# A change to a kernel

A Trainium2 kernel in raw Bass. Each change is traced through the code before it is run; then its result is given, and at the end why.

## The inputs

From the reference program:

~~~python
D_MODEL = 2048
BATCH = 1
SEQ = 256
DEPTH = 1
HEAD_DIM = 64
N_MIX_HEADS = D_MODEL // HEAD_DIM
A_HEADS = 3 * N_MIX_HEADS // 8
B_GROUPS = N_MIX_HEADS // 4
C_HEADS = N_MIX_HEADS - A_HEADS - B_GROUPS
A_WIDTH = A_HEADS * HEAD_DIM
B_WIDTH = B_GROUPS * HEAD_DIM
C_WIDTH = C_HEADS * HEAD_DIM
D_MIX = A_WIDTH + B_WIDTH + C_WIDTH
DILATED_PATTERNS = ((128, 1), (512, 4), (2048, 16))
BLOCK = 128
REL_BUCKETS = 32
REL_MAX_DISTANCE = 2048
CHUNK = 128
W_LORA = 64
A_LORA = 64
G_LORA = 256
C_LORA = W_LORA + A_LORA + G_LORA
C_IN_COLS = 3 * C_WIDTH + C_LORA
RWKV_GN_EPS = 64e-5
MEM_TOKENS = 256
MEM_HEADS = 4
MEM_HEAD_DIM = 128
MEM_INNER = MEM_HEADS * MEM_HEAD_DIM
D_FF = 5632
CONV_WIDTH = 3
IN_COLS = 3 * A_WIDTH + 2 * B_WIDTH + C_IN_COLS
NORM_EPS = 1e-6
NEG_INF = -1e30
DEPTH_2 = 2
HEAD_DIM_2 = 128
WINDOW = 128
RMS_EPS = 1e-6
NEG_INF_2 = -1e30
SWA_HEADS = 8
SWA_KV_HEADS = 2
SWA_WIDTH = SWA_HEADS * HEAD_DIM_2
SWA_KV_WIDTH = SWA_KV_HEADS * HEAD_DIM_2
def setup_inputs(seed=0):
    out = dict(first_inputs(seed))
    for name, value in second_inputs(seed + 1).items():
        if name != "x":
            out[name + "_2"] = value
    return out
def setup_inputs(seed=0):
    import zlib
    import numpy as np
    out = dict(_drawn_inputs(seed))
    spreads = {}
    factors = {'rwkv_a0': 3.366,
     'rwkv_k_k': 8.0,
     'rwkv_ln_bias': 8.0,
     'ffn_conv_b': 7.701,
     'norm_g_2': 8.0,
     'swa_sink_2': 8.0,
     'mla_q_norm_2': 8.0,
     'mla_w_uq_2': 3.237,
     'mla_kv_norm_2': 8.0,
     'diff_lambda_2': 2.766,
     'diff_subln_2': 8.0,
     'final_norm_2': 2.865}
    for name, (base, spread) in spreads.items():
        noise = np.random.default_rng([zlib.crc32(name.encode()), seed]).standard_normal(out[name].shape)
        drawn = base * np.exp(spread * noise) if base else spread * noise
        out[name] = jnp.asarray(drawn.astype(out[name].dtype))
    for name, factor in factors.items():
        out[name] = (out[name] * factor).astype(out[name].dtype)
    return out
~~~

## The kernel

This version passes the check below. Parts that the changes do not touch are left out, as marked.

~~~python
from contextlib import ExitStack
import math
import numpy as np
import concourse.bass as bass
from concourse import mybir
F32 = mybir.dt.float32
F32R = mybir.dt.float32r
I32 = mybir.dt.int32
ALU = mybir.AluOpType
ACT = mybir.ActivationFunctionType
AX = mybir.AxisListType
P = 128
S = 256
TB = S // P
D = 2048
KB = D // P
HD = 64
A_H, B_G, C_H = 12, 8, 12
A_W, B_W, C_W = A_H * HD, B_G * HD, C_H * HD
# ... lines 20 to 28 left out
LAYERS = 2
# ... lines 30 to 53 left out
        self.pe1, self.act1, self.dve1, self.pool1 = chain.n
    def __getitem__(self, name):
        return self.value[name]
class Stage:
# ... lines 58 to 60 left out
        self.n_cols, self.units, self.kb, self.n = n_cols, units, kb, kb * n_cols
# ... lines 62 to 68 left out
    def unit(self, g):
        return self.U + self.units * g
    def parity(self, g):
# ... lines 72 to 88 left out
def lanes_of(n_lanes, lengths):
    left, jobs, nxt = [0] * n_lanes, [[] for _ in range(n_lanes)], 0
# ... lines 91 to 99 left out
def hybrid_two_blocks(nc, I, out):
    with ExitStack() as ctx:
# ... lines 102 to 107 left out
        h_hi, h_lo = h_both[:, 0], h_both[:, 1]
# ... lines 109 to 111 left out
        w_hi = sb("w_hi", [P, 2, 2048], F32R)
        w_lo = sb("w_lo", [P, 2, 2048], F32R)
# ... lines 114 to 116 left out
        arena = sb("arena", [P, ARENA])
# ... lines 118 to 125 left out
        PS = ctx.enter_context(nc.psum_tensor("PS", [P, 8, 512], F32))
# ... lines 127 to 134 left out
        def sp_(at, *dims):
            return view(spare, at, dims)
        def rw(at, *dims):
            return view(raw_flat, at, dims)
        def ar(at, *dims):
            return view(arena, at, dims)
        def sd(at, *dims):
            return view(side, at, dims)
# ... lines 143 to 153 left out
        CAT = 12032
# ... lines 155 to 179 left out
        hi_made, lo_made, unit_used, act_evac, dve_evac, squared, gained = (
# ... lines 181 to 214 left out
        ST2 = []
        for layer in range(LAYERS):
# ... lines 217 to 225 left out
        class Group:
            def __init__(self, st, c, i=None):
                self.st, self.c, self.i = st, c, i
                self.parity = st.parity(c)
                if st.wide is not None:
                    self.bank = st.wide_bank(c)
                self.first = st.unit(c)
                self.g = self.plus(2, c)
            def plus(self, by, k):
                return k if self.i is None else self.i * by + k
            def unit(self, k):
                return self.plus(2 * self.st.units, self.first + k)
            def slot_filled(self, j):
                return self.plus(8 * self.st.units, 16 * ((self.first + j) // 4 + 1))
            def number(self, k):
                return self.plus(2, self.st.G + self.c + k)
        def end_of(st):
            return Group(st, st.groups - 1)
        def load_units(sp, q, first=0, end=None):
            st = q.st
            for j in range(first, end or st.units):
                slot = (q.first + j) % 4
# ... lines 248 to 254 left out
                sp.dma_start(dst, src).then_inc(landed[slot], 16)
# ... lines 256 to 258 left out
        def split_hi(act, q, j):
            st, slot = q.st, (q.first + j) % 4
            if st is ST_UP:
                act.wait_ge(right_landed[slot], q.plus(32, 16 * (q.c + 1)))
            act.wait_ge(landed[slot], q.slot_filled(j))
            if q.first + j >= 2:
                act.wait_ge(unit_used, q.unit(j - 1))
            act.activation(w_hi[:, slot % 2, :st.n], raw[:, slot, :st.n], ACT.Copy).then_inc(hi_made, 1)
        def split_lo(dve, q, j):
            st, slot = q.st, (q.first + j) % 4
            dve.wait_ge(hi_made, q.unit(j + 1))
            dve.tensor_tensor(w_lo[:, slot % 2, :st.n], raw[:, slot, :st.n], w_hi[:, slot % 2, :st.n].bitcast(F32),
                              ALU.subtract).then_inc(lo_made, 1)
        def evac_scalar(act, q):
            act.wait_ge(unit_used, q.unit(q.st.units))
            q.st.scalar_evac(act, q)
        def evac_vector(dve, q):
            dve.wait_ge(unit_used, q.unit(q.st.units))
            q.st.vector_evac(dve, q)
        def group_scalar(act, q, before=None, made=0):
# ... lines 279 to 289 left out
        def group_vector(dve, q, before=None, made=0, between=iter(())):
# ... lines 291 to 321 left out
        def products_scalar(act, st, before=None, made=0, more=False, opening=None, ahead=None, ends=True):
# ... lines 323 to 329 left out
        def products_vector(dve, st, before=None, made=0, more=False, opening=None, ahead=None, scale=iter(())):
# ... lines 331 to 341 left out
        def three_pass(pe, ps, l_hi, l_lo, r_hi, r_lo, start, stop, skip=False):
            pe.matmul(ps, l_hi, r_hi, start=start, stop=False, skip_group_check=skip)
            pe.matmul(ps, l_hi, r_lo, start=False, stop=False, skip_group_check=skip)
            return pe.matmul(ps, l_lo, r_hi, start=False, stop=stop, skip_group_check=skip)
        def multiply(pe, q, j, row=None, ready=None):
            st, bank, slot = q.st, (2 * q.parity, 2 * q.parity + 1), (q.first + j) % 2
            if j == 0 and st.G + q.c >= 2:
                late = 0 if st.wide == 0 and q.c == 0 and q.i is None else -1
                pe.wait_ge(act_evac, q.number(late))
                pe.wait_ge(dve_evac, q.number(late))
            pe.wait_ge(lo_made, q.unit(j + 1))
            if ready:
                ready()
            wh = w_hi[:, slot, :st.n].rearrange("p (k n) -> p k n", k=st.kb)
            wl = w_lo[:, slot, :st.n].rearrange("p (k n) -> p k n", k=st.kb)
            end = st.units * st.kb - 1
            last = None
            if st.tok:
                c0, n = st.tok
                at_once = bool(st.ch)
                for t in range(TB):
                    for k in range(st.kb):
                        kk = j * st.kb + k
                        o = PS[:, bank[1], t * n:(t + 1) * n] if at_once else PS[:, bank[t], :n]
                        hi, lo = st.left(kk) if st.left else (h_hi[:, kk, :], h_lo[:, kk, :])
# ... lines 367 to 371 left out
            if st.wide is not None:
                c0, n = st.ch
                for c in range(n // P):
# ... lines 375 to 380 left out
                    for k in range(st.kb):
                        kk = j * st.kb + k
                        pe.matmul(sums, wh[:, k, cs], h_both[:, :, kk, :], start=kk == 0, stop=False, skip_group_check=True)
                    for k in range(st.kb):
                        kk = j * st.kb + k
                        last = pe.matmul(sums[:, 0, :], wl[:, k, cs], h_hi[:, kk, :], start=False, stop=kk == end,
                                         skip_group_check=True)
            elif st.ch:
                c0, n = st.ch
                for c in range(n // P):
                    for k in range(st.kb):
                        kk = j * st.kb + k
                        o = PS[:, bank[c // 2], (c % 2) * S:(c % 2 + 1) * S]
                        cs = slice(c0 + c * P, c0 + (c + 1) * P)
# ... lines 395 to 400 stand in the diff
            for g in range(1 if opening else 0, st.groups):
                for j in range(st.units):
                    multiply(pe, Group(st, g), j, row if g == 1 and j == 0 else None)
                    yield
        def size(ap):
            return int(np.prod(ap.shape[1:]))
        def plain_evac(st, dst_a, dst_b):
            def scalar(act, q):
                d = dst_a(q.g)
                act.activation(d, PS[:, 2 * q.parity, :size(d)], ACT.Copy).then_inc(act_evac, 1)
            def vector(dve, q):
                d = dst_b(q.g)
                dve.tensor_copy(d, PS[:, 2 * q.parity + 1, :size(d)]).then_inc(dve_evac, 1)
            st.scalar_evac, st.vector_evac = scalar, vector
        def scaled_evac(st, dst_a, dst_b, scale):
            def scalar(act, q):
                d = dst_a(q.g)
                act.wait_ge(scale.pool, scale["rstd"])
                act.activation(d, PS[:, 2 * q.parity, :size(d)], ACT.Copy, scale=scale.rstd[:, 0:1]).then_inc(act_evac, 1)
            def vector(dve, q):
                d = dst_b(q.g)
                dve.wait_ge(scale.pool, scale["rstd"])
                dve.tensor_scalar(d, PS[:, 2 * q.parity + 1, :size(d)], scale.rstd[:, 1:2], None, ALU.mult)\
                   .then_inc(dve_evac, 1)
            st.scalar_evac, st.vector_evac = scalar, vector
        def scaled_to_channels(st, at, blk0, scale):
            def half(g, b):
                return blocks_in(arena[:, bass.ds(g * 1024 + (at + blk0 * S + 512 * b), 512)], 2)
            def scalar(act, q):
                act.activation(half(q.g, 0), blocks_in(PS[:, 2 * q.parity, :], 2), ACT.Copy).then_inc(act_evac, 1)
            def vector(dve, q):
# ... lines 432 to 434 left out
                dve.wait_ge(act_evac, q.number(1))
                dve.tensor_tensor(half(q.g, 0), half(q.g, 0), row, ALU.mult).then_inc(dve_evac, 1)
# ... lines 437 to 447 left out
        def scaled_wide_evac(st, dst, scale):
# ... lines 449 to 451 left out
            def scalar(act, q):
                act.activation(blocks_in(dst(q.g), n), wide_sums(q, 0, 0, n), ACT.Copy).then_inc(act_evac, 1)
            def vector(dve, q):
                d = blocks_in(dst(q.g), n)
                dve.wait_ge(act_evac, q.number(1))
# ... lines 457 to 459 left out
                dve.tensor_tensor(d, d, scale.row.unsqueeze(1).to_broadcast([P, n, S]), ALU.mult).then_inc(dve_evac, 1)
            st.scalar_evac, st.vector_evac = scalar, vector
        def wide_evac(st, dst):
            n = st.ch[1] // P
            def scalar(act, q):
                act.activation(blocks_in(dst(q.g), n), wide_sums(q, 0, 0, n), ACT.Copy).then_inc(act_evac, 1)
            def vector(dve, q):
                d = blocks_in(dst(q.g), n)
                dve.wait_ge(act_evac, q.number(1))
                dve.tensor_tensor(d, d, wide_sums(q, 1, 0, n), ALU.add).then_inc(dve_evac, 1)
# ... lines 470 to 476 left out
        def bc_scalar(act, q):
            act.activation(ar(Z_C, 512), PS[:, 2 * q.parity, :], ACT.Copy).then_inc(act_evac, 1)
        def bc_vector(dve, q):
            dve.tensor_copy(z_b[:, :, 768:1024], PS[:, 2 * q.parity + 1, :].rearrange("p (t n) -> p t n", t=TB))\
               .then_inc(dve_evac, 1)
# ... lines 482 to 484 left out
        def vb_scalar(act, q):
            bank = PS[:, 2 * q.parity, :]
            act.activation(z_v[:, 0, 512:768], bank[:, 0:256], ACT.Copy)
            act.activation(z_b[:, 0, 0:256], bank[:, 256:512], ACT.Copy).then_inc(act_evac, 1)
        def vb_vector(dve, q):
            bank = PS[:, 2 * q.parity + 1, :]
            dve.tensor_copy(z_v[:, 1, 512:768], bank[:, 0:256])
            dve.tensor_copy(z_b[:, 1, 0:256], bank[:, 256:512]).then_inc(dve_evac, 1)
# ... lines 493 to 497 left out
        def sandwich(st, ssq4, sums0):
# ... lines 499 to 502 left out
            def scalar(act, q):
                bank = PS[:, 2 * q.parity, :]
                act.activation(chunk(squares, 0, q.g), bank, ACT.Square, accum_out=ssq4[:, 0, bass.ds(q.g, 1)])
                act.activation(chunk(cat, 0, q.g), bank, ACT.Copy).then_inc(act_evac, 1)
            def vector(dve, q):
                bank = PS[:, 2 * q.parity + 1, :]
                dve.tensor_tensor(chunk(y, 1, q.g), bank, ga(q.g), ALU.mult)
                dve.tensor_copy(chunk(cat, 1, q.g), bank).then_inc(dve_evac, 1)
            def scalar_end(act, q):
                act.wait_ge(dve_evac, q.number(1))
                act.activation(chunk(squares, 1, q.g), chunk(cat, 1, q.g), ACT.Square,
                               accum_out=ssq4[:, 1, bass.ds(q.g, 1)]).then_inc(squared, 1)
            def vector_end(dve, q):
                dve.wait_ge(act_evac, q.number(1))
                dve.tensor_tensor(chunk(y, 0, q.g), chunk(cat, 0, q.g), ga(q.g), ALU.mult).then_inc(gained, 1)
            def scalar_last(act, q):
                act.wait_ge(first_rows, st.early)
                scalar(act, q)
                act.wait_ge(unit_used, q.unit(q.st.units))
# ... lines 522 to 525 left out
            def vector_rest(dve):
                q = end_of(st)
                dve.tensor_tensor(chunk(y, 1, q.g), PS[:, 2 * q.parity + 1, :], ga(q.g), ALU.mult).then_inc(dve_evac, 1)
                dve.wait_ge(dve_evac, q.number(1))
            st.scalar_evac, st.vector_evac, st.scalar_end, st.vector_end = scalar, vector, scalar_end, vector_end
            st.scalar_last, st.vector_last, st.vector_rest = scalar_last, vector_last, vector_rest
        def sandwich_in_place(st, ssq4, sums0):
# ... lines 533 to 536 left out
            def scalar(act, q):
                bank = PS[:, 2 * q.parity, :]
                act.activation(chunk(0, q.g), bank, ACT.Copy)
                act.activation(ar(FF_JUNK, 512), bank, ACT.Square, accum_out=ssq4[:, 0, bass.ds(q.g, 1)])\
                   .then_inc(act_evac, 1)
# ... lines 542 to 638 left out
        def quarters_ready(add):
            def ready(pe, k):
                if k % 4 == 0:
                    pe.wait_ge(add.dve, add[f"x{k // 4}"])
# ... lines 643 to 717 left out
        def turn_pair_tensor(pe, j, n, block, ready=None):
# ... lines 719 to 723 left out
            for k in (2 * n, 2 * n + 1):
                for t in range(TB):
                    at = ((k % 2) * 2 + t) * P
# ... lines 727 to 749 left out
        def opening_tensor(pe, st, j, block, ready=None):
# ... lines 751 to 759 left out
        def opening_scalar(act, st, j, gain=None, rows=iter(()), made=1):
# ... lines 761 to 772 left out
        def opening_vector(dve, st, j, gain=None, rows=iter(()), made=1):
# ... lines 774 to 785 left out
        def unscaled_opening_scalar(act, st, j, gain, squares=iter(()), made=1):
# ... lines 787 to 803 left out
        def unscaled_opening_vector(dve, st, j, gain, quarters=iter(()), made=1):
# ... lines 805 to 819 left out
        def rows_ready(nj):
            def ready(pe, k):
                if k in (0, 4, 8):
                    pe.wait_ge(nj.act, nj[f"a{k // 4}"])
                    pe.wait_ge(nj.dve, nj[f"b{k // 4}"])
# ... lines 825 to 829 left out
        def add_vector(dve, j, ssq, y=y):
# ... lines 831 to 844 left out
        def prepare_tensor(pe):
# ... lines 846 to 849 left out
            for n in range(CB // 2):
# ... lines 851 to 854 left out
                for k in range(2):
                    for t_ in range(TB):
                        at = (t_ * 2 + k) * P
# ... lines 858 to 875 left out
        def prepare_vector(dve):
            for n, k0 in enumerate(SHIFTS):
                diff, z = ar(CAT + (A_W + B_W) * (n % 2), 3, S), zc[:, k0:k0 + 3, :]
# ... lines 879 to 1037 left out
        def lane_of(name, banks, mem, mats, rr, sa, s1, solve, le):
            at_, first = mem
            return dict(name=name, chain=Chain(new, name), banks=banks, mats=mats, kk=at_(first, S), a=at_(first + S, S),
                        bt=at_(first + 2 * S, S), R=rr[0](rr[1], 2, P), SA=sa[0](sa[1], 2, P), S1=s1[0](s1[1], P),
                        X=solve[0](solve[1], 4, P), XT=solve[0](solve[1] + 512, 4, P),
                        U=solve[0](solve[1] + 1024, 4, P), L=le[0](le[1], S), E=le[0](le[1] + S, S),
# ... lines 1044 to 1072 left out
        def own(bank, c=0):
# ... lines 1074 to 1076 left out
        def block_views(j):
            lane, b = j.lane, j.b
            U = lane["U"]
            return (lane, *lane["banks"], zc[:, b, :], zc[:, CB + b, :], U[:, 0:2, :].rearrange("p i t -> p (i t)"),
                    U[:, 2:4, :].rearrange("p i t -> p (i t)"), slice(b * P, (b + 1) * P))
        def recur_tensor(pe, j):
            lane, A, B, r, k, u0, u1, bs = block_views(j)
            mats, X, XT, U, a, kk, bt = (lane[n] for n in ("mats", "X", "XT", "U", "a", "kk", "bt"))
# ... lines 1085 to 1189 left out
        def recur_scalar(act, j):
            lane, A, B, r, k, u0, u1, bs = block_views(j)
            XT, a, kk, bt, L, E = (lane[n] for n in ("XT", "a", "kk", "bt", "L", "E"))
# ... lines 1193 to 1248 left out
        def recur_vector(dve, j):
            lane, A, B, r, k, u0, u1, bs = block_views(j)
            mats, X, XT, U, a, kk, L, E = (lane[n] for n in ("mats", "X", "XT", "U", "a", "kk", "L", "E"))
# ... lines 1252 to 1351 left out
        def finish_tensor(pe, j, made, bank, at=0):
# ... lines 1353 to 1374 left out
        def finish_vector(dve, j, made, bank, mean, var, sq, vb_, at0=0, gates_made=None):
# ... lines 1376 to 1440 left out
        a_norm.kind, a_norm.lane, a_norm.ssq, a_norm.rstd = "norm", head_lanes[1], col(2), col(2)
# ... lines 1442 to 1519 left out
        def put_aside(dve, j):
# ... lines 1521 to 1524 left out
            for t_ in range(TB):
                at = t_ * P + (h % 2) * HD
# ... lines 1527 to 1532 left out
        def attention_norm_scalar(act, j):
# ... lines 1534 to 1536 left out
            act.activation(attention_junk(0), cat[:, 0, 0:A_W], ACT.Square, accum_out=j.ssq[:, 0:1]).then_inc(j.act, 1)
# ... lines 1538 to 1572 left out
        def rounds(n):
            for _ in range(n):
                yield
# ... lines 1576 to 1591 left out
                yield from finish_tensor(pe, j, j.made, j.lane["bank"])
# ... lines 1593 to 1621 left out
        ZT, ZTOK = 0, 4608
# ... lines 1623 to 1625 left out
        W_UQ, W_UKV, DIST, DISTM = 16128, 18432, 20480, 20992
        SINK, LAM, SUBLN, TRIG, INV, POS = 21504, 21512, 21768, 21896, 22024, 22056
        AV, AG, CQ, CKV, KR, BG, CV, CG = 0, 256, 1280, 1664, 1920, 1984, 2496, 3008
        def heads(lanes, n, name, pairs, scale, v, put, put_steps, bias=None, sink=None, put_act=""):
            jobs = []
# ... lines 1631 to 1639 left out
        LANE_BANKS = (2, 3, 0, 1, 4, 5, 6, 7)
        lanes = [dict(chain=Chain(new, f"lane{n}", ("pe", "act", "dve")), bank=LANE_BANKS[n], s=sp_(1024 * n, 512), p=sp_(1024 * n + 512, 512), nm=col(2),
# ... lines 1642 to 1645 left out
        local_lanes = [dict(chain=Chain(new, f"local{n}", ("pe", "act", "dve")), bank=4 + n, s=local_room(n)[0], p=local_room(n)[1], nm=col(2),
                            den=col(2), ex=col(2)) for n in range(4)]
        def on_lanes(jobs, picks, waits, lanes=lanes):
            per_lane = []
            for lane, picked in zip(lanes, picks):
                made = []
                for n, i in enumerate(picked):
                    job = jobs[i]
                    j = Steps(lane["chain"], pe=job["pe"], act=job["act"], dve=job["dve"])
                    j.job, j.lane, j.starts = job, lane, waits if n == 0 else None
                    job["steps"] = j
                    made.append(j)
                per_lane.append(made)
            return per_lane
        def head_tensor(pe, j):
            job, bank, s_, p_ = j.job, j.lane["bank"], j.lane["s"], j.lane["p"]
            if j.starts:
                j.starts(pe)
            else:
# ... lines 1665 to 1672 stand in the diff
                                     stop=m == len(job["pairs"]) - 1)
            last.then_inc(j.pe, 1)
            yield
            yield
            pe.wait_ge(j.act, j["exp1"])
            for kb in range(TB):
                for t_ in range(TB):
                    last = pe.transpose(PS[:, bank, (kb * TB + t_) * P:(kb * TB + t_ + 1) * P],
                                        p_[:, t_ * S + kb * P:t_ * S + (kb + 1) * P], ident[:, :])
# ... lines 1682 to 1685 left out
            for t_ in range(TB):
                for kb in range(TB):
                    last = pe.matmul(PS[:, bank, t_ * P:(t_ + 1) * P], s_[:, (kb * TB + t_) * P:(kb * TB + t_ + 1) * P],
                                     job["v"][:, kb, :], start=kb == 0, stop=kb == TB - 1)
# ... lines 1690 to 1842 left out
        def mem_starts(pe):
            pe.wait_ge(act_evac, ST_MEM_Q.G1)
            pe.wait_ge(dve_evac, ST_MEM_Q.G1)
# ... lines 1846 to 1853 left out
        def up_scalar(act, q):
            if q.c >= 2:
                act.wait_ge(gated_made, q.plus(2, q.c - 1))
            act.activation(rows_up[:, q.parity, :, :], wide_sums(q, 0), ACT.Copy).then_inc(act_evac, 1)
        up_scale = []
        def up_vector(dve, q):
            scale, = up_scale
            dve.wait_ge(act_evac, q.number(1))
# ... lines 1862 to 1865 left out
            dve.tensor_tensor(up, up, scale.row.unsqueeze(1).to_broadcast([P, 4, S]), ALU.mult).then_inc(dve_evac, 1)
        def conv_scalar(act, q):
            act.wait_ge(dve_evac, q.number(1))
# ... lines 1869 to 1885 left out
        def gate_scalar(act, q):
            act.wait_ge(taps, q.plus(4, 2 * q.c + 2))
            act.activation(conv[:, q.parity, 0:2, :], conv[:, q.parity, 0:2, :], ACT.Gelu_apprx_tanh).then_inc(gelu_made, 1)
        def gate_vector(dve, q):
            dve.wait_ge(gelu_made, q.plus(2, q.c + 1))
            dve.tensor_tensor(act_ff[:, bass.ds(q.g * (2 * S), 2 * S)],
                              conv[:, q.parity, 0:2, :].rearrange("p c n -> p (c n)"),
                              conv[:, q.parity, 2:4, :].rearrange("p c n -> p (c n)"), ALU.mult).then_inc(gated_made, 1)
# ... lines 1894 to 1945 left out
        def down_first_scalar(act):
            before = end_of(ST_UP)
            for j in range(ST_DOWN.units):
                act.wait_ge(gated_made, 2 * j + 2)
                if j == FF_EARLY // 4:
                    act.wait_ge(unit_used, ST_UP.U1)
                act.activation(down_hi(j), gated_blocks(j), ACT.Copy).then_inc(ff_hi, 1)
                split_hi(act, Group(ST_DOWN, 0), j)
# ... lines 1954 to 1960 left out
        def down_first_vector(dve):
            before = end_of(ST_UP)
            for j in range(ST_DOWN.units):
# ... lines 1964 to 1966 left out
                split_lo(dve, Group(ST_DOWN, 0), j)
                if j == 1:
                    evac_vector(dve, before)
                elif j == 2:
                    conv_vector(dve, before)
                elif j == 3:
                    gate_vector(dve, before)
                yield
        w_uq, w_ukv = ar(W_UQ, 3, 768), ar(W_UKV, 2, 1024)
# ... lines 1976 to 1984 stand in the diff
        places = Steps(Chain(new, "places"), pool="d0 d1", act="abs sin",
                       dve="dist far dist_far pos a0 a1 cos k0 k1 k2 r0 r1 over add0 under add1 clip")
        pos_f = col(TB)
        d_i = arena[:, DISTM:DISTM + TB * S].bitcast(I32)
        k_i = arena[:, POS:POS + 128].bitcast(I32)
        k_f = arena[:, POS + 128:POS + 256]
        turns = ar(TRIG, 128)
        def places_vector(dve):
# ... lines 1993 to 2011 left out
            dve.tensor_scalar(k_f, turns, 1 / (2 * math.pi), None, ALU.mult).then_inc(places.dve, 1)
# ... lines 2013 to 2025 left out
            dve.tensor_scalar(k_f, turns, math.pi, -2 * math.pi, ALU.is_gt, ALU.mult).then_inc(places.dve, 1)
            dve.wait_ge(places.dve, places["over"])
            dve.tensor_tensor(turns, turns, k_f, ALU.add).then_inc(places.dve, 1)
            dve.wait_ge(places.dve, places["add0"])
            dve.tensor_scalar(k_f, turns, -math.pi, 2 * math.pi, ALU.is_lt, ALU.mult).then_inc(places.dve, 1)
            dve.wait_ge(places.dve, places["under"])
            dve.tensor_tensor(turns, turns, k_f, ALU.add).then_inc(places.dve, 1)
            dve.wait_ge(places.dve, places["add1"])
            dve.tensor_scalar(turns, turns, 3.1415925, -3.1415925, ALU.min, ALU.max).then_inc(places.dve, 1)
            yield
            yield
        def places_scalar(act):
# ... lines 2038 to 2046 left out
            act.activation(turns, turns, ACT.Sin).then_inc(places.act, 1)
# ... lines 2048 to 2053 left out
        def kv_evac(st, scale):
            def scalar(act, q):
# ... lines 2056 to 2059 left out
                last.then_inc(act_evac, 1)
            def vector(dve, q):
                dve.wait_ge(scale.dve, scale["row"])
                dve.tensor_tensor(ar(ZT + 8 * S, 2, S), blocks_in(PS[:, 2 * q.parity, :], 2),
                                  scale.row.unsqueeze(1).to_broadcast([P, 2, S]), ALU.mult).then_inc(dve_evac, 1)
            st.scalar_evac, st.vector_evac = scalar, vector
        def out2_scalar(act, q):
            act.activation(y2[:, bass.ds(q.g * 512, 512)], PS[:, 2 * q.parity, :], ACT.Copy).then_inc(act_evac, 1)
        def out2_vector(dve, q):
            xs = x[:, 1, bass.ds(q.g * 512, 512)]
            dve.tensor_tensor(xs, xs, PS[:, 2 * q.parity + 1, :], ALU.add).then_inc(dve_evac, 1)
        def out2_vector_end(dve, q):
            dve.wait_ge(act_evac, q.number(1))
# ... lines 2073 to 2077 left out
        def out2_vector_last(dve, q):
            out2_vector_end(dve, q)
            dve.wait_ge(unit_used, q.unit(q.st.units))
# ... lines 2081 to 2084 left out
        def squares_of(layer):
            def scalar_end(act, q):
# ... lines 2087 to 2089 left out
                for t in (0, 1) if q.c == q.st.groups - 1 else (1, 0):
                    if t:
                        act.wait_ge(dve_evac, q.number(1))
# ... lines 2093 to 2099 left out
        for layer, st in enumerate(ST2):
# ... lines 2101 to 2117 left out
        L2 = []
        for layer in range(LAYERS):
            L2.append(dict(
# ... lines 2121 to 2125 left out
                diff=Steps(diff_chain, act="silu", pool="cg0 cg1 rstd", dve="mean n00 n01 n10 n11"),
# ... lines 2127 to 2204 left out
        def ranks_scalar(act, layer):
# ... lines 2206 to 2208 left out
            for (c0, nb, gname, dst), n in zip(RANKS, "qk"):
                wd = nb * P
                if n == "q":
                    act.wait_ge(act_evac, ST2[layer]["tok_end"].G1)
                    act.wait_ge(places.act, places["sin"])
                    for js in L2[layer]["local"][2:]:
                        act.wait_ge(js[-1].pe, js[-1]["mixed"])
                act.activation(ar(QR, wd), ztok[:, 0, c0:c0 + wd], ACT.Square,
                               accum_out=L2[layer][n + "ss"][:, 0:1]).then_inc(r.act, 1)
# ... lines 2218 to 2230 left out
            for blk in range(3):
# ... lines 2232 to 2234 left out
                act.activation(ar(QRT + blk * S, S), PS[:, turn_bank(b), 0:S], ACT.Copy).then_inc(r.act, 1)
        def ranks_vector(dve, layer):
            r = L2[layer]["ranks"]
            yield
            for (c0, nb, gname, dst), n in zip(RANKS, "qk"):
                wd, ss, rs = nb * P, L2[layer][n + "ss"], L2[layer][n + "rs"]
                if n == "q":
                    dve.wait_ge(dve_evac, ST2[layer]["tok_end"].G1)
                    dve.wait_ge(act_evac, ST2[layer]["tok_end"].G1)
                square_vector(dve, ztok[:, 1, c0:c0 + wd], ar(QR + 512, wd), ss).then_inc(r.dve, 1)
# ... lines 2245 to 2276 left out
        def ranks_gpsimd(pool, layer):
            r = L2[layer]["ranks"]
            for n in "qk":
                pool.wait_ge(r.dve, r[n + "mean"])
                power_minus_half(pool, L2[layer][n + "rs"], 2).then_inc(r.pool, 1)
# ... lines 2282 to 2285 left out
        def put_gated(g0):
            def put(dve, j, t_, ps, rden):
                h = j.job["h"]
                if j.job["name"] == "swa" and t_ == 0:
                    g = L2[j.job["layer"]]["gates"]
# ... lines 2291 to 2294 left out
        def put_diff(dve, j, t_, ps, rden):
            h, second = j.job["h"] // 2, j.job["h"] % 2
            d = diff_out[:, t_, h * P:(h + 1) * P]
# ... lines 2298 to 2301 left out
            first = j.job["mate"]["steps"]
            dve.tensor_tensor(rden, rden, L2[layer]["neg_lam"], ALU.mult).then_inc(j.dve, 1)
            dve.wait_ge(j.dve, j[f"lam{t_}"])
            dve.wait_ge(first.dve, first[f"put{t_}"])
            dve.scalar_tensor_tensor(out=d, in0=ps, scalar=rden, in1=d, op0=ALU.mult, op1=ALU.add).then_inc(j.dve, 1)
        def put_diff_scalar(act, j):
            h, second = j.job["h"] // 2, j.job["h"] % 2
            ssq = L2[j.job["layer"]]["ssq"]
# ... lines 2310 to 2320 stand in the diff
                pe.wait_ge(act_evac, st["c_vg"].G1)
                pe.wait_ge(dve_evac, st["c_vg"].G1)
                pe.wait_ge(small_in, 80 * (layer + 1))
                pe.wait_ge(places.dve, places["dist_far"])
                pe.wait_ge(g.act, g["exp"])
                pe.wait_ge(g.dve, g["subln"])
                pe.wait_ge(r.act, r["rc2"])
            def local_starts(pe):
                st = ST2[layer]
                pe.wait_ge(act_evac, st["kv"].G1)
                pe.wait_ge(dve_evac, st["kv"].G1)
# ... lines 2332 to 2334 left out
            swa = heads(lanes, 8, "swa", lambda h: [(zt2[:, h, :], zt2[:, 8 + h // 4, :])], SC,
                        lambda h: ztok[:, :, AV + (h // 4) * P:AV + (h // 4 + 1) * P], put_gated(AG), plain_put,
                        bias=lambda h: (dist_far, -slopes(8)[h] / SC), sink=lambda h: ar(SINK, 8)[:, h:h + 1])
            diff = heads(lanes, 8, "diff", lambda j: [(zt2[half_rows(j), 10 + j // 2, :], zt2[half_rows(j), 14 + j // 2, :])],
                         DSC, lambda j: ztok[:, :, CV + (j // 2) * P:CV + (j // 2 + 1) * P], put_diff, diff_put_steps,
                         bias=lambda j: (dist, -slopes(4)[j // 2] / DSC), put_act=" sq0 sq1")
            mla = heads(lanes, 4, "mla",
                        lambda h: [(mq[:, h, :], mk[:, h, :]), (qrt[half_rows(h), h // 2, :], krt[half_rows(h), :])],
                        (P + 64) ** -0.5, lambda h: mv[:, :, h * P:(h + 1) * P], put_gated(BG), plain_put)
            for a, b in zip(diff[0::2], diff[1::2]):
                b["mate"] = a
            latents = dict(kind="latents", name="latents", pe="q0 q1 k0 k1 v0 v1", act="q0c q1c k0c k1c", dve="v0c v1c")
            jobs = [latents] + diff + mla
            for job in swa + jobs:
                job["layer"] = layer
            for job in mla[1:]:
                job["idle"] = LATENT_ROUNDS
# ... lines 2352 to 2360 stand in the diff
            if j.starts:
                j.starts(pe)
            else:
                pe.wait_ge(j.dve, j.dve0)
            freed = None
            for n, n_k, wsrc, src, stride in (("q", 3, w_uq, cq_t, 192), ("k", 2, w_ukv, ckv_t, 256)):
# ... lines 2367 to 2390 left out
        def latents_scalar(act, j):
            for n, dst in (("q", MQ), ("k", MK)):
                for hp in range(2):
# ... lines 2394 to 2396 left out
                    act.activation(sd(dst + hp * 512, 512), PS[:, j.lane["bank"], :], ACT.Copy).then_inc(j.act, 1)
# ... lines 2398 to 2400 left out
            yield
        def latents_vector(dve, j):
            for _ in range(4):
                yield
                yield
            for t_ in range(TB):
# ... lines 2407 to 2413 stand in the diff
            pe.wait_ge(j.act, j["k1c"])
            pe.wait_ge(j.dve, j["v1c"])
        def lane_tensor(pe, j):
            for _ in range(j.job.get("idle", 0)):
                yield
            yield from (latents_tensor if j.job["kind"] == "latents" else head_tensor)(pe, j)
        def lane_scalar(act, j):
            for _ in range(j.job.get("idle", 0)):
                yield
            yield from (latents_scalar if j.job["kind"] == "latents" else head_scalar)(act, j)
        def lane_vector(dve, j):
            for _ in range(j.job.get("idle", 0)):
                yield
            yield from (latents_vector if j.job["kind"] == "latents" else head_vector)(dve, j)
        lanes2 = [second_heads(layer) for layer in range(LAYERS)]
        def lanes_end(made):
            return [m[-1] for m in made if m]
        def mixed_block(t_, k):
# ... lines 2432 to 2442 stand in the diff
                    last = pe.transpose(PS[:, MIXED_BANKS[n], at:at + P], mixed_block(t, k), ident[:, :])
            last.then_inc(j.pe, 1)
        def mixed_hi(act, j, n):
            act.wait_ge(j.pe, j[f"t{n}"])
            act.activation(h_hi[:, 2 * n:2 * n + 2, :].rearrange("p k n -> p (k n)"), PS[:, MIXED_BANKS[n], :], ACT.Copy)\
               .then_inc(j.act, 1)
        def mixed_lo(dve, j, n):
            dve.wait_ge(j.act, j[f"hi{n}"])
# ... lines 2451 to 2547 stand in the diff
        scaled_to_tokens(ST_MEM_V, v_mem, 0, n_mem)
        mem_rows = ar(0, TB, D)
        mem_squared = new("mem_squared")
        n_x, t_x = norm_job(), turn_job()
        t_out = turn_job()
# ... lines 2553 to 2559 left out
        n_l, t_l, t_mixed = [], [], []
        for layer in range(LAYERS):
            n_l.append(scale_job(add_ffn, L2_ROW, L2_TILE) if layer == 0 else rows_norm[layer - 1])
            t_l.append(turn_job())
            t_mixed.append(turn_job(single=False))
            rows_norm.append(scale_job(None, L2_ROW, L2_TILE) if layer < LAYERS - 1 else
                             summed_norm_job(dict(dve="sum mean out00 out01 out10 out11", pool="rstd")))
            evacuations(ST2[layer], n_l[layer])
        final = rows_norm[-1]
        final_gain = ar(W_UQ, D)
# ... lines 2570 to 2580 left out
        def out_opening_tensor(pe):
# ... lines 2582 to 2586 left out
            for u in range(4):
                pe.wait_ge(t_out.dve, t_out[f"lo{4 * u + 3}"])
# ... lines 2589 to 2643 left out
        def lanes_made(e, made):
            for j in lanes_end(made):
                e.wait_ge(j.dve, j.dve1)
        def mixer(e, recur, side, first=iter(())):
# ... lines 2648 to 2651 left out
        def outputs_ready(layer):
            def ready(pe, k):
                if k % 4 == 0:
                    pe.wait_ge(gained, 12 + 4 * (layer - 1) + k // 4 + 1)
# ... lines 2656 to 2700 left out
        def _(pe):
# ... lines 2702 to 2735 left out
            for layer in range(LAYERS):
                st = ST2[layer]
                ready = outputs_ready(layer) if layer else quarters_ready(add_ffn)
# ... lines 2739 to 3078 left out
~~~

## The check

Each version is built for the chip and then run in the instruction-level simulator with its race detector on. The run must end, and the outputs must be finite and agree with the reference within bounds. A version can fail by a data race, a semaphore race, a deadlock, NaN or inf, wrong values, a read of memory that it has not written, or a refusal by the build. The simulator fills memory that was never written with NaN and refuses most reads of bytes that still belong to an earlier tile. The race detector takes semaphore waits and drains, with what follows from them, as order. Queue order serves between TensorE's matmuls and transposes, except in the row-tile case below; on another engine it does not order a compute instruction's write after an earlier compute instruction's read, whatever the distance. It also counts as data races, when nothing orders them, two engines on one PSUM bank and 32-partition quadrant, reads included; two matmuls from different row tiles of one tiling mode into one bank and quadrant; and two Pool instructions in which different Q7 cores both read or both write the same 16 partitions, the cores being counted from each operand's start partition. A wait on an engine's compute instruction covers its earlier compute instructions. Most reads of SBUF or PSUM bytes last written under another tensor's name are refused, padding included.

## Change 1, to the kernel above

~~~diff
--- before.py
+++ after.py
@@ -395,6 +395,22 @@
                         last = three_pass(pe, o, wh[:, k, cs], wl[:, k, cs], h_hi[:, kk, :], h_lo[:, kk, :],
                                           kk == 0 and c % 2 == 0, kk == end, True)
             last.then_inc(unit_used, 1)
+        def multiply_rows(pe, q, j, t, ready=None):
+            st, bank, slot = q.st, 2 * q.parity + t, (q.first + j) % 2
+            if j == 0 and t == 0:
+                pe.wait_ge(act_evac, q.number(-1))
+                pe.wait_ge(dve_evac, q.number(-1))
+            pe.wait_ge(lo_made, q.unit(j + 1))
+            if ready:
+                ready()
+            wh = w_hi[:, slot, :st.n].rearrange("p (k n) -> p k n", k=st.kb)
+            wl = w_lo[:, slot, :st.n].rearrange("p (k n) -> p k n", k=st.kb)
+            for k in range(st.kb):
+                kk = j * st.kb + k
+                last = three_pass(pe, PS[:, bank, :st.n_cols], h_hi[:, kk, t * P:(t + 1) * P], h_lo[:, kk, t * P:(t + 1) * P],
+                                  wh[:, k, :], wl[:, k, :], kk == 0, kk == st.units * st.kb - 1)
+            if t == TB - 1:
+                last.then_inc(unit_used, 1)
         def products_tensor(pe, st, opening=None, row=None):
             if opening:
                 yield from opening
@@ -1665,8 +1681,7 @@
                 pe.wait_ge(j.dve, j.dve0)
             if job["name"] == "mla":
                 wait_latents(pe, job["layer"])
-                turns = t_mixed[job["layer"]]
-                pe.wait_ge(turns.dve, turns["lo3"])
+                diff_made(pe, job["layer"])
             for t_ in range(TB):
                 for m, (q, k) in enumerate(job["pairs"]):
                     last = pe.matmul(PS[:, bank, t_ * S:(t_ + 1) * S], q[:, t_ * P:(t_ + 1) * P], k, start=m == 0,
@@ -1976,9 +1991,9 @@
         uq4, ukv4 = (m.rearrange("p k (h n) -> p k h n", h=4) for m in (w_uq, w_ukv))
         dist, dist_far = ar(DIST, TB * S), ar(DISTM, TB * S)
         pos_i = arena[:, POS:POS + S + TB].bitcast(I32)
-        MQ, MK, MV, DIFF_JUNK = 2048, 3072, 6144, 7168
+        MQ, MK, DIFF_JUNK = 3072, 7168, ZT
         CQT, CKVT, QR, ROT, TMP, QRT, KRT = (CAT + n for n in (0, 768, 1280, 1920, 2688, 3008, 3520))
-        DIFF = QR
+        DIFF, MV = QR, ROT
         trig = ar(TRIG, 2, TB, L2_HALF)
         y2 = ar(0, D)
         diff_out = ar(DIFF, TB, 512)
@@ -2310,11 +2325,15 @@
             if second:
                 for t_ in range(TB):
                     act.wait_ge(j.dve, j[f"put{t_}"])
-                    act.activation(sd(DIFF_JUNK + P * (4 * t_ + h), P), diff_out[:, t_, h * P:(h + 1) * P], ACT.Square,
+                    act.activation(ar(DIFF_JUNK + P * (4 * t_ + h), P), diff_out[:, t_, h * P:(h + 1) * P], ACT.Square,
                                    accum_out=ssq[:, 4 * t_ + h:4 * t_ + h + 1]).then_inc(j.act, 1)
         def diff_put_steps(h):
             return "lam0 put0 lam1 put1" if h % 2 else "put0 put1"
-        mq, mk, mv, qrt, krt = sd(MQ, 4, S), sd(MK, 4, S), sd(MV, TB, 512), ar(QRT, 2, S), ar(KRT, S)
+        mq, mk, mv, qrt, krt = sd(MQ, 4, S), sd(MK, 4, S), ar(MV, TB, 512), ar(QRT, 2, S), ar(KRT, S)
+        late_lanes = [dict(lanes[n], bank=(0, 1, 4, 5)[n], s=sp_(at, 512), p=sp_(at + 512, 512))
+                      for n, at in enumerate((2048, 3072, 6144, 7168))]
+        late_lanes += [dict(lanes[4 + n], bank=(6, 0, 1, 4)[n], s=ar(W_UQ + 1024 * n, 512), p=ar(W_UQ + 1024 * n + 512, 512))
+                       for n in range(4)]
         def second_heads(layer):
             def starts(pe):
                 st, g, r = ST2[layer], L2[layer]["gates"], L2[layer]["ranks"]
@@ -2352,9 +2371,10 @@
             L2[layer].update(latents=latents, diff_heads=diff,
                              local=on_lanes(swa, [[n, 4 + n] for n in range(4)], local_starts, local_lanes))
             DIFF_, MLA = 1, 9
-            picks = [[DIFF_ + 0, DIFF_ + 4], [DIFF_ + 1, DIFF_ + 5], [0, MLA], [MLA + 1], [DIFF_ + 2, DIFF_ + 6],
-                     [DIFF_ + 3, DIFF_ + 7], [MLA + 2], [MLA + 3]]
-            return on_lanes(jobs, picks, starts)
+            for n in (2, 3):
+                diff[n]["idle"] = 2
+            picks = [[DIFF_ + n, DIFF_ + 4 + n] for n in range(4)] + [[0, MLA], [MLA + 1], [MLA + 2], [MLA + 3]]
+            return on_lanes(jobs, picks, starts, late_lanes)
         LATENT_ROUNDS = 13
         def latents_tensor(pe, j):
             bank = j.lane["bank"]
@@ -2407,7 +2427,7 @@
                 yield
                 yield
                 dve.wait_ge(j.pe, j[f"v{t_}"])
-                dve.tensor_copy(sd(MV + 512 * t_, 512), PS[:, j.lane["bank"], :]).then_inc(j.dve, 1)
+                dve.tensor_copy(ar(MV + 512 * t_, 512), PS[:, j.lane["bank"], :]).then_inc(j.dve, 1)
             yield
         def wait_latents(pe, layer):
             j = L2[layer]["latents"]["steps"]
@@ -2432,11 +2452,10 @@
             return (ztok[:, t_, AG + k * P:AG + (k + 1) * P] if k < 8 else
                     diff_out[:, t_, (k - 8) * P:(k - 7) * P] if k < 12 else
                     ztok[:, t_, BG + (k - 12) * P:BG + (k - 11) * P])
-        MIXED_ROUND, MIXED_SPLIT = 2, 5
-        MIXED_BANKS = (6, 7, 6, 7, 6, 7, 4, 5)
+        MIXED_BANKS = (7, 7, 7, 7, 7, 5, 7, 5)
         def mixed_turn(pe, j, n):
-            if n in (2, 3):
-                pe.wait_ge(j.dve, j[f"lo{n - 2}"])
+            if n:
+                pe.wait_ge(j.dve, j[f"lo{n - 1 if n < 5 else n - 2 if n > 5 else 3}"])
             for k in (2 * n, 2 * n + 1):
                 for t in range(TB):
                     at = ((k % 2) * 2 + t) * P
@@ -2451,97 +2470,96 @@
             dve.tensor_tensor(h_lo[:, 2 * n:2 * n + 2, :].rearrange("p k n -> p (k n)"), PS[:, MIXED_BANKS[n], :],
                               h_hi[:, 2 * n:2 * n + 2, :].rearrange("p k n -> p (k n)").bitcast(F32),
                               ALU.subtract).then_inc(j.dve, 1)
+        def diff_made(e, layer):
+            for js in lanes2[layer][0:4]:
+                e.wait_ge(js[-1].dve, js[-1].dve1)
         def local_made(e, layer):
             for js in L2[layer]["local"]:
                 e.wait_ge(js[-1].dve, js[-1].dve1)
-        def free_lanes_made(e, layer):
-            for n in (0, 1, 4, 5):
-                j = lanes2[layer][n][-1]
-                e.wait_ge(j.dve, j.dve1)
         def mixed_tensor(pe, layer, j):
-            yield from rounds(MIXED_ROUND)
+            q = Group(ST2[layer]["out"], 0)
+            yield
             local_made(pe, layer)
-            for n in (0, 1):
+            for n in range(4):
                 mixed_turn(pe, j, n)
-            yield
-            yield
-            for n in (2, 3):
+                yield
+                if n == 2:
+                    multiply_rows(pe, q, 0, 0, ready=lambda: pe.wait_ge(j.dve, j["lo1"]))
+                if n == 3:
+                    multiply_rows(pe, q, 0, 1)
+                yield
+            yield from rounds(5)
+            d = L2[layer]["diff"]
+            for t in range(TB):
+                multiply_rows(pe, q, 1, t, ready=lambda: pe.wait_ge(j.dve, j["lo3"]))
+            yield
+            pe.wait_ge(d.dve, d["n11"])
+            for n in (4, 5):
                 mixed_turn(pe, j, n)
             yield
+            multiply_rows(pe, q, 2, 0, ready=lambda: pe.wait_ge(j.dve, j["lo5"]))
+            yield
+            yield
+            multiply_rows(pe, q, 2, 1)
+            yield
         def mixed_scalar(act, layer, j):
-            yield from rounds(MIXED_ROUND + 1)
-            for n in (0, 1):
+            q = Group(ST2[layer]["out"], 0)
+            split_hi(act, q, 0)
+            yield
+            yield
+            for n in range(4):
                 mixed_hi(act, j, n)
-            yield
-            yield
-            for n in (2, 3):
+                yield
+                yield
+            yield from rounds(3)
+            diff_made(act, layer)
+            split_hi(act, q, 1)
+            yield
+            yield
+            yield
+            for n in (4, 5):
                 mixed_hi(act, j, n)
-            yield from rounds(MIXED_SPLIT + 3)
-            free_lanes_made(act, layer)
-            split_hi(act, Group(ST2[layer]["out"], 0), 0)
+            split_hi(act, q, 2)
             yield
         def mixed_vector(dve, layer, j):
-            yield from rounds(MIXED_ROUND + 1)
-            for n in (0, 1):
+            q, ssq, d = Group(ST2[layer]["out"], 0), L2[layer]["ssq"], L2[layer]["diff"]
+            split_lo(dve, q, 0)
+            yield
+            yield
+            for n in range(4):
                 mixed_lo(dve, j, n)
-            yield
-            yield
-            for n in (2, 3):
-                mixed_lo(dve, j, n)
-            yield from rounds(MIXED_SPLIT)
-            ssq, d = L2[layer]["ssq"], L2[layer]["diff"]
+                yield
+                yield
+            yield from rounds(3)
             for job in L2[layer]["diff_heads"]:
                 dve.wait_ge(job["steps"].act, job["steps"].act1)
             dve.tensor_scalar(ssq, ssq, 1.0 / P, EPS, ALU.mult, ALU.add).then_inc(d.dve, 1)
-            yield
-            yield
+            split_lo(dve, q, 1)
             yield
             run(diff_rows(dve, layer))
-            split_lo(dve, Group(ST2[layer]["out"], 0), 0)
+            yield
+            yield
+            for n in (4, 5):
+                mixed_lo(dve, j, n)
+            split_lo(dve, q, 2)
             yield
         def mixed_opening_tensor(pe, layer, j):
-            st, d = ST2[layer]["out"], L2[layer]["diff"]
-            multiply(pe, Group(st, 0), 0, ready=lambda: pe.wait_ge(j.dve, j["lo1"]))
-            yield
             lanes_made(pe, lanes2[layer])
-            pe.wait_ge(d.dve, d["n11"])
-            for n in (4, 5):
-                mixed_turn(pe, j, n)
-            multiply(pe, Group(st, 0), 1, ready=lambda: pe.wait_ge(j.dve, j["lo3"]))
-            yield
             for n in (6, 7):
                 mixed_turn(pe, j, n)
-            multiply(pe, Group(st, 0), 2, ready=lambda: pe.wait_ge(j.dve, j["lo5"]))
-            yield
-            multiply(pe, Group(st, 0), 3, ready=lambda: pe.wait_ge(j.dve, j["lo7"]))
+            multiply(pe, Group(ST2[layer]["out"], 0), 3, ready=lambda: pe.wait_ge(j.dve, j["lo7"]))
             yield
         def mixed_opening_scalar(act, layer, j):
-            q = Group(ST2[layer]["out"], 0)
             lanes_made(act, lanes2[layer])
-            split_hi(act, q, 1)
-            yield
-            for n in (4, 5):
-                mixed_hi(act, j, n)
-            yield
-            split_hi(act, q, 2)
             for n in (6, 7):
                 mixed_hi(act, j, n)
-            yield
-            split_hi(act, q, 3)
+            split_hi(act, Group(ST2[layer]["out"], 0), 3)
             yield
         def mixed_opening_vector(dve, layer, j):
-            q = Group(ST2[layer]["out"], 0)
             lanes_made(dve, lanes2[layer])
-            split_lo(dve, q, 1)
-            yield
-            for n in (4, 5):
-                mixed_lo(dve, j, n)
-            yield
-            split_lo(dve, q, 2)
             for n in (6, 7):
                 mixed_lo(dve, j, n)
-            yield
-            split_lo(dve, q, 3)
+            split_lo(dve, Group(ST2[layer]["out"], 0), 3)
             yield
         n_mem, t_mem = scale_job(None, MEM_ROW, MEM_TILE, "sq1 mean", Chain(new, "mem_norm")), turn_job()
         scaled_to_channels(ST_MEM_K, K_MEM, 0, n_mem)
~~~

### Trace

1. Hunks in order.
 - New `multiply_rows`: banks `2*parity+t`, `w_hi`/`w_lo` slot, `lo_made`, `unit_used` (one increment, at t=1).
 - `head_tensor`: MLA heads wait `diff_made` in place of `lo3`.
 - Offsets: MQ becomes 3072 and MK 7168 in `side`; MV moves from `side` to `arena` at ROT; DIFF stays QR; DIFF_JUNK moves to `arena` at ZT=0.
 - `put_diff_scalar` and `mv` follow into `arena`. New `late_lanes`: banks 0,1,4,5 then 6,0,1,4; rooms in `spare` and at W_UQ.
 - `second_heads`: new picks, `idle` 2 for diff jobs 2 and 3.
 - `latents_vector`: writes MV in `arena`.
 - MIXED_BANKS become 7 and 5. The mixed and opening generators are rewritten, with units 0, 1 and 2 of the out stage moved earlier.

2. `multiply_rows` accumulation. For t=0 and t=1 the sums go to different banks. `start` is `kk == 0`, true only in unit 0, k=0, so each bank's written bits are cleared once. Units 1 and 2 continue with `start=False`; unit 3 comes from `multiply` with `bank[t]`, the same banks if st.tok is the token form. With `q.c == 0`, the first call waits for both evacuations up to `q.number(-1)`. The stop flag is never met before unit 3, and `last_mm` has no effect by the Trainium skill (PSUM page). This closes.

3. `unit_used` counts. For unit j, t=1 gives one increment on the last matmul. TensorE matmuls complete in program order by the TensorE page, so t=0 is covered. `split_hi` for j=2 waits for `q.unit(1)`, that is unit 0 finished, before slot 0 is rewritten. Unit 1's wait reaches back to the preceding stage. The `split_lo` writer waits for the matching `hi_made`, which follows the same wait. No suspicion stays open.

4. Does unit 0's split run over a lane's room? The rooms are `sp_` 2048, 3072, 6144 and 7168, each 1024 wide. If `spare` covers `w_hi` then `w_lo` (2·2048 each), these are the slot 1 halves, and unit 0 in slot 0 takes 0..2047 and 4096..6143. Unit 1 in slot 1 is split after `diff_made(act, layer)`. The line that defines `spare` is left out; the pattern is consistent.

5. PSUM banks. Diff lanes hold 0,1,4,5; latents and MLA 0 hold 6; MLA 1, 2, 3 hold 0,1,4. The latter pass `diff_made(pe, ...)`, which waits for each diff lane's final DVE step, before the first score matmul. Mixed turns use bank 7 for n=0..4; n=5 uses 5 after `n11`, which follows the diff heads. The sequence of waits is n=1→lo0, n=2→lo1, n=3→lo2, n=4→lo3, n=5→lo3, n=6→lo4 (bank 7), n=7→lo5 (bank 5). Each bank reuse follows its last reader. Bank 7 against local lane 3 is closed by `local_made(pe, layer)`. Whether bank 6's last local read precedes the latents rests on left-out lines of the rank code.

6. MLA rooms at W_UQ. Four rooms of 1024 run 16128..20223, below DIST=20480, inside `w_uq` and `w_ukv`. The latents read those weights; every MLA head passes `wait_latents`, which waits `k1c` and `v1c`, so the weights of this layer are dead. The reload for the next layer and the load of `final_gain = ar(W_UQ, D)` stand in left-out lines, so their waits cannot be judged.

7. `side` moves: MQ takes 3072..4095 and MK 7168..8191, disjoint from each other. DIFF_JUNK takes arena 0..1023, which is `zt2` blocks 0 to 3, the first four swa queries. The writer `act.activation(ar(DIFF_JUNK + ...))` follows `put`, which follows diff PE work; those swa heads are the first jobs of the local lanes. `y2` at 0 is written after out units that follow `n11`, which follows the diff heads' `act1`. This closes for y2.

8. MV in `arena`. Question: is its range free of `diff_out`? Offsets from CAT: QR=1280, ROT=1920, TMP=2688, QRT=3008. `diff_out = ar(DIFF, TB, 512)` has TB=S//P=2, so 1024 columns: 1280..2303. `mv = ar(MV, TB, 512)` is 1920..2943. MV ends below QRT, but the start falls inside `diff_out`: 1920..2303 is shared. In `diff_out`, t=1 begins at 1792, so h=0 is 1792..1919 and h=1,2,3 are 1920..2303. In `mv`, t=0, head 0,1,2 are the same 384 columns. Before the change MV was at `side` 6144, another tensor.

9. Are the two lives disjoint in time? `latents_vector` writes `ar(MV + 512*0, 512)` after four pairs of rounds, near round 9, while the MLA heads read `mv` only after `diff_made`. First trip: diff jobs 2 and 3 (h=1) start with idle 2 and put near rounds 7 to 8; the v0 copy near round 9 then overwrites h=1, t=1. Later trip: diff jobs 4..7 (h=2,3) put t=1 at 2048..2303 after v0, overwriting MLA heads 1 and 2 of `mv`. Last: `diff_rows` rescales all of `diff_out`, and mixed blocks 9, 10, 11 for t=1 are read by `mixed_turn` n=4,5 only after `n11`.

10. Can any order save both? MLA heads need `mv` after `diff_made`, and `diff_out` must survive from the puts until `mixed_turn(4)` and `(5)`. v0 is written once, and no second copy exists. Whichever writer comes last in 1920..2303 destroys the other's values, both still to be read. Values are wrong on every schedule; they are finite, since both sides are written numbers.

11. Would a race be flagged earlier? Both writers are on VectorE. The ACT square of h=1, t=1 reads 1920..2047; the v0 copy waits only `j.pe` v0, which presumably follows `k1c` on ACT. The exact issue round of the square against `k1c` lies in left-out lines. MLA value matmuls against `n10`/`n11` are likely ordered: the matmuls come several rounds later, behind waits that may cover DVE. A race is possible, not certain.

12. Weighing. The overlap of `MV` = ROT with the 1024 columns of `DIFF` = QR is certain and corrupts attention outputs of both kinds in tokens 128..255 of diff and keys 0..127 of MLA. A race report on the same bytes is the second possibility, and the W_UQ reload a third. Forecast: wrong values.

Verdict before the run: it gives wrong values (chance of passing: 6 in 100).

### Result

The version failed with a data race.

~~~text
RaceCondition: Single-core race (core 0)
WRITE(arena) without proper synchronization with prior op READ(arena) which is Activation instruction #908, but this WRITE is only synchronized with Activation instructions through #906.
Prior Instruction I-12983 : ACT Activation wait:S[lane1_dve]>=21 out=[dt.float32@arena_set+768:[[22400, 128], [1, 128]], dt.float32@small_set+239:[[512, 128], [1, 1]]] in=[dt.float32@arena_set+14080:[[22400, 128], [1, 128]], 0, 1, 0] func=ActivationFunctionType.Square  update:S[lane1_act]++1
Current Instruction I-15827 : DVE TensorCopy wait:S[lane4_pe]>=5 out=[dt.float32@arena_set+13952:[[22400, 128], [1, 512]]] in=[dt.float32@PS_set+3072:[[4096, 128], [1, 512]]]  update:S[lane4_dve]++1
~~~

## Trying a fix

Step 8 found it: `MV` = ROT overlaps `diff_out`. The write at 13952 is the v0 copy; the read at 14080 is the ACT square of h=2, t=1, #908, ordered only through #906. `MV` needs 1024 columns outside live `diff_out`; CQT is dead by then.

~~~diff
--- before.py
+++ after.py
@@ -1994,5 +1994,5 @@
         MQ, MK, DIFF_JUNK = 3072, 7168, ZT
         CQT, CKVT, QR, ROT, TMP, QRT, KRT = (CAT + n for n in (0, 768, 1280, 1920, 2688, 3008, 3520))
-        DIFF, MV = QR, ROT
+        DIFF, MV = QR, CQT
         trig = ar(TRIG, 2, TB, L2_HALF)
         y2 = ar(0, D)
~~~

`mv` becomes 12032..13055, ending before `diff_out` at 13312. The v0 copy covers only CQT columns, read by the earlier q products; the v1 copy, which reaches 256 columns into CKVT, waits for the last latent product. Both waits are on PE, so the reads are ordered. Left-out uses of CQT or CKVT, and the reloads at W_UQ over the MLA rooms, remain the risk, since the first race may have hidden one. Chance of passing: 72 in 100.

The patched version passed the check.

The patched version passed (not run on a chip). The run confirms that `mv` at 12032..13055, clear of `diff_out`, removes the fault. The patch cures it by new placement, adds no wait and gives up no part of the change: `MV` stays in `arena`. That the q products and the v products are the last readers of CQT and CKVT is partly a guess, since most of `latents_tensor` is left out.

## Why change 1 failed

The check decides it: a write needs a wait that covers the earlier read on another engine. Before the change `MV` was in `side`, so the copy could not touch `diff_out`. A chip could be harmed too: the Trainium skill's architecture page says that engines run in parallel and synchronize only through semaphores. Order alone would not be enough, since both tensors are still needed.

The trace in hindsight. Step 8 found the overlap, and step 10's destruction of values follows from the code (not run). Step 11 is where the forecast failed: "A race is possible, not certain." It had noted that the copy "waits only `j.pe` v0", then presumed that ordering through `k1c` might cover the ACT squares. The printed `latents_vector` waits for no diff step; the ACT completion of the diff heads is waited for in `mixed_vector`, through `job["steps"].act1`. Step 12 then put the final values above a report raised during the run.

Step 9 miscounts: `latents_vector` yields 8 + 2 = 10 times before the v0 copy, not about 9. It also asserted that jobs 4..7 put t=1 after v0, while in the message a square of such a job is the prior operation. That misplacing kept the reported pair out of step 11, which weighed only the h=1 square. Step 6's suspicion of the W_UQ reload, ranked third in step 12, is not a demonstrated fault: those rooms are the same in the patched version, which passed.

To carry over. When a buffer is moved onto another tensor's columns, compute both full extents. If they overlap, check whether the new writer is ordered after every earlier reader, directly or through a chain of waits, before ranking wrong values above a race. Between compute instructions, queue order serves only between TensorE's matmuls and transposes, except in the row-tile case, so a reader on the writer's own VectorE counts too.
